# A change to a kernel

A Trainium2 kernel in Tile. Each change is traced through the code before it is run; then its result is given, and at the end why.

## The inputs

From the reference program:

~~~python
D_MODEL = 1024
BATCH = 1
SEQ = 512
DEPTH = 1
DEC_BATCH = 8
DEC_SEQ = 1
PAST_LEN = 1024
PAGE_SIZE = 128
SSM_W = D_MODEL // 2
SSM_GROUP = 16
SSM_GROUPS = SSM_W // SSM_GROUP
SSM_STATE = 64
HEAD_DIM = 64
N_HEADS = (D_MODEL - SSM_W) // HEAD_DIM
KV_HEADS = 2
Q_PER_KV = N_HEADS // KV_HEADS
NSA_W = N_HEADS * HEAD_DIM
MIX_W = SSM_W + NSA_W
KV_W = KV_HEADS * HEAD_DIM
CMP_BLOCK = 32
CMP_STRIDE = 16
CMP_HID = 2 * HEAD_DIM
SLC_BLOCK = 64
TOP_N = 16
N_LOCAL_BLOCKS = 2
WINDOW = 512
Q_BLOCK = 128
ROPE_THETA = 500000.0
ROPE_DIM = HEAD_DIM // 4
RMS_EPS = 1e-6
NEG_INF = -1e30
IN_W = 2 * SSM_W + 2 * NSA_W + 6 * KV_W + 3 * N_HEADS
IN_SPLITS = (SSM_W, 2 * SSM_W, 2 * SSM_W + NSA_W, 2 * SSM_W + 2 * NSA_W, 2 * SSM_W + 2 * NSA_W + 6 * KV_W)
kernel_name = 'hymba_s5_nsa_decode_step'
~~~

The reference program's inputs, by name, type and shape:

~~~text
x_prompt: float32 [1, 512, 1024]
x_sample: float32 [8, 1, 1024]
cache_kv: float32 [1, 80, 128, 4, 2, 64]
cache_win: float32 [1, 8, 512, 2, 2, 64]
state_ssm_re: float32 [1, 8, 32, 64]
state_ssm_im: float32 [1, 8, 32, 64]
page_table: int32 [8, 8]
norm_w: float32 [1, 1024]
w_in: float32 [1, 1024, 2840]
gate_b: float32 [1, 8, 3]
q_norm_w: float32 [1, 64]
k_norm_w: float32 [1, 3, 64]
cmp_pe: float32 [1, 2, 32, 64]
cmp_w1: float32 [1, 2, 2048, 128]
cmp_b1: float32 [1, 2, 128]
cmp_w2: float32 [1, 2, 128, 64]
ssm_lam_re: float32 [1, 32, 64]
ssm_lam_im: float32 [1, 32, 64]
ssm_log_step: float32 [1, 32]
ssm_b_re: float32 [1, 32, 64, 16]
ssm_b_im: float32 [1, 32, 64, 16]
ssm_c_re: float32 [1, 32, 16, 64]
ssm_c_im: float32 [1, 32, 16, 64]
ssm_d: float32 [1, 512]
w_glu: float32 [1, 512, 1024]
w_out: float32 [1, 1024, 1024]
~~~

## The kernel

This version passes the check below. Parts that the changes do not touch are left out, as marked.

~~~python
import math
from contextlib import ExitStack
import concourse.bass as bass
import concourse.tile as tile
from concourse import mybir
from concourse._compat import with_exitstack
F32 = mybir.dt.float32
F32R = mybir.dt.float32r
BF16 = mybir.dt.bfloat16
I32 = mybir.dt.int32
AF = mybir.ActivationFunctionType
ALU = mybir.AluOpType
AX = mybir.AxisListType
AFTER = mybir.DependencyInfo(mybir.DependencyClass.Sync, mybir.DependencyReason.DATA)
PSUM = bass.MemoryType.PSUM
# ... lines 16 to 36 left out
):
    nc = tc.nc
    G, T = nc.gpsimd, nc.tensor
# ... lines 40 to 50 left out
    V, S = PsumFirst(nc.vector), PsumFirst(nc.scalar)
# ... lines 52 to 62 left out
    def pt_(name, cols=1024, dt=F32, parts=128):
        return big.tile([parts, cols], dt, tag="P", name=nm(name), bufs=NP)
# ... lines 65 to 68 left out
    def st(shape, name, dt=F32, bufs=1, tag=None):
        n = nm(name)
        return sm.tile(shape, dt, tag=tag or n, name=n, bufs=bufs)
# ... lines 72 to 80 left out
    def pb(use):
        tag = ROUTE[use]
        return psum.tile([128, 512], F32, tag=tag, name=nm(tag), bufs=BANKS[tag])
# ... lines 84 to 87 left out
        T.matmul(out, ah, bh, start=start, stop=False, skip_group_check=True)
        T.matmul(out, al, bh, start=False, stop=False, skip_group_check=True)
        T.matmul(out, ah, bl, start=False, stop=stop, skip_group_check=True)
# ... lines 91 to 131 left out
        for _ in range(n):
# ... lines 133 to 181 left out
        tiles = []
# ... lines 183 to 224 left out
    def row_table(i):
# ... lines 226 to 230 left out
        if i % 2:
            S.copy(rsT[:, 128 * i - 128:128 * i + 128], pr[0][:, 128 * i - 128:128 * i + 128])
        return (c_,)
    xsT = st([128, 64], "xsT", tag="xsT")
    def sample_scale():
# ... lines 236 to 239 left out
        V.tensor_tensor(xsT.rearrange("p (k n) -> p k n", n=8), p[:, 0:64].rearrange("p (k n) -> p k n", n=8),
                        nwT.unsqueeze(2).to_broadcast([128, 8, 8]), op=ALU.mult)
        return (i_,)
    def sample_split():
        for kp in range(4):
            dst = h3(hTh[kp])[:, :, 512:520]
            p3 = xsT[:, 16 * kp:16 * kp + 16].rearrange("p (k n) -> p k n", n=8)
            S.copy(dst, p3)
            i_ = V.tensor_tensor(h3(hTl[kp])[:, :, 512:520], p3, dst.bitcast(F32), op=ALU.subtract)
# ... lines 249 to 263 left out
    with ExitStack() as s_:
        for i_ in tail:
            s_.enter_context(tc.issue_after(i_.ins))
        Wu.append(prep(256))
    last["x"] = last["split"]
    def chan_mm(W, evac_b, evac_a, first=False):
        A = pb("a")
        if first:
            for k in range(8):
                for c2 in range(2):
                    csl = slice(128 * c2, 128 * c2 + 128)
# ... lines 275 to 278 left out
            for k in range(8):
                for c2 in range(2):
                    csl = slice(128 * c2, 128 * c2 + 128)
# ... lines 282 to 285 left out
        for c2 in range(2):
            csl = slice(128 * c2, 128 * c2 + 128)
# ... lines 288 to 301 left out
    def u_mm(wc, W):
        ts = [k3("uT", 528) for _ in range(2)]
# ... lines 304 to 314 left out
        for c2 in range(2):
# ... lines 316 to 322 left out
            U.append(tv)
# ... lines 324 to 332 left out
    identb = st([128, 128], "identb", BF16)
    with tc.issue_after(last["x"].ins):
        V.tensor_copy(identb, ident)
    identr = st([128, 128], "identr", F32R)
    with tc.issue_after(last["x"].ins):
        V.tensor_copy(identr, ident)
    causb = st([128, 128], "causb", BF16)
    with tc.issue_after(last["x"].ins):
        V.tensor_copy(causb, cst[:, C_CAUS:C_CAUS + 128])
    cmaskb = st([128, 4, 32], "cmaskb", BF16)
    with tc.issue_after(last["x"].ins):
        V.tensor_copy(cmaskb.rearrange("p a b -> p (a b)"), cst[:, C_CMASK:C_CMASK + 128])
    kvt = [big.tile([128, 768], F32, tag="kv", name=f"kvt{i}", bufs=5) for i in range(4)]
    kvs = big.tile([8, 768], F32, tag="kv", name="kvs", bufs=5)
# ... lines 347 to 354 left out
    def put(i, c, src, copy):
        n, kv_, qk_ = rowset(i)
        if c < 2:
            copy(qk_[:, 256 * c:256 * c + 256], src[:, 0:256])
            return
        kd = c - 2
        copy(kv_[:, 256 * kd:256 * kd + 256], src[:, 0:256])
# ... lines 362 to 366 left out
    def qkv_prep(c):
        n = QKV[c][1]
        pz = pb("ph")
        def use(raw, k0, nk):
            for k in range(k0, k0 + nk):
                q = k % 4
                T.matmul(pz[32 * q:32 * q + 8, :n], xsT[:, 8 * k:8 * k + 8], raw[:, k - k0], start=(k < 4), stop=(k >= 4),
                         skip_group_check=True, tile_position=(0, 32 * q))
        W = prep(*QKV[c], use=use)
        zs = k3("zs", n, 8)
        S.copy(zs, pz[0:8, :n])
        for q in range(1, 4):
            V.tensor_tensor(zs, pz[32 * q:32 * q + 8, :n], zs, op=ALU.add)
        put(4, c, zs, S.copy)
        return W
    def qkv_mm(c, W):
        n = QKV[c][1]
        for i in range(4):
            tsl = slice(128 * i, 128 * i + 128)
# ... lines 386 to 393 left out
    with tc.issue_after(last["x"].ins):
        V.tensor_copy(lsb.rearrange("p (a n) -> p a n", n=64), ls.unsqueeze(2).to_broadcast([16, 2, 64]))
# ... lines 396 to 416 left out
    def exp_exact(out, x, n, r):
# ... lines 418 to 420 left out
        V.tensor_scalar(n, n, MAGIC, None, op0=ALU.subtract)
# ... lines 422 to 424 left out
        V.tensor_scalar(n, n, 127.0, 8388608.0, op0=ALU.add, op1=ALU.mult)
# ... lines 426 to 429 left out
        V.scalar_tensor_tensor(out, out, 1.0, pw2.bitcast(F32), op0=ALU.add, op1=ALU.mult)
    exp_exact(dt_, spT[:, 34:50], t1, t2)
    V.tensor_tensor(nr, lr, dt_, op=ALU.mult)
    V.tensor_tensor(ang, li, dt_, op=ALU.mult)
    exp_exact(mag, nr, t1, t2)
    V.tensor_scalar(t2, ang, 1.0 / (2 * pi), MAGIC, op0=ALU.mult, op1=ALU.add)
    V.tensor_scalar(t2, t2, MAGIC, None, op0=ALU.subtract)
# ... lines 437 to 442 left out
    V.tensor_scalar(ur, t1, 1536.0, None, op0=ALU.add)
    V.tensor_scalar(ur, ur, 1536.0, None, op0=ALU.subtract)
    V.tensor_tensor(ui, t1, ur, op=ALU.subtract)
# ... lines 446 to 448 left out
    S.activation(cs, t2, AF.Sin, bias=hpi, scale=-1.0)
# ... lines 450 to 454 left out
    UW = [st([128, 16, NE], "UW", bufs=2, tag="Ssl") for _ in range(2)]
    gk = lambda t: t.rearrange("p (g k) -> p g k", k=NE)
    th_, tn = k2("th", 16 * NE), k2("tn", 16 * NE)
    kb = kk8.unsqueeze(1).to_broadcast([128, 16, NE])
    V.tensor_tensor(gk(th_), ur.unsqueeze(2).to_broadcast([128, 16, NE]), kb, op=ALU.mult)
    V.tensor_scalar(tn, th_, 1.0 / (2 * pi), MAGIC, op0=ALU.mult, op1=ALU.add)
    V.tensor_scalar(tn, tn, MAGIC, None, op0=ALU.subtract)
# ... lines 462 to 464 left out
    V.tensor_tensor(gk(tn), ui.unsqueeze(2).to_broadcast([128, 16, NE]), kb, op=ALU.mult)
    V.tensor_tensor(th_, th_, tn, op=ALU.add)
# ... lines 467 to 469 left out
    S.activation(UW[0].rearrange("p g k -> p (g k)"), tn, AF.Sin, bias=hpi, scale=-1.0)
    V.tensor_tensor(ar, mag, cs, op=ALU.mult)
    V.tensor_tensor(ai, mag, sn, op=ALU.mult)
    V.tensor_tensor(den, lr, lr, op=ALU.mult)
    V.tensor_tensor(t1, li, li, op=ALU.mult)
    V.tensor_tensor(den, den, t1, op=ALU.add)
    V.reciprocal(den, den)
    V.tensor_scalar(nr, ar, 1.0, None, op0=ALU.subtract)
    V.tensor_tensor(t1, nr, lr, op=ALU.mult)
    V.tensor_tensor(t2, ai, li, op=ALU.mult)
    V.tensor_tensor(t1, t1, t2, op=ALU.add)
    V.tensor_tensor(fr, t1, den, op=ALU.mult)
    V.tensor_tensor(t1, ai, lr, op=ALU.mult)
    V.tensor_tensor(t2, nr, li, op=ALU.mult)
    V.tensor_tensor(t1, t1, t2, op=ALU.subtract)
    V.tensor_tensor(fi, t1, den, op=ALU.mult)
    def cmul(eng, orr, oi, xr, xi, yr, yi, s1, s2):
        eng.tensor_tensor(s1, xr, yr, op=ALU.mult)
        eng.tensor_tensor(s2, xi, yi, op=ALU.mult)
        eng.tensor_tensor(orr, s1, s2, op=ALU.subtract)
# ... lines 490 to 499 left out
    bc = lambda t, e, n: t[:, e:e + 1].to_broadcast([128, n, 16])
# ... lines 501 to 503 left out
    V.tensor_tensor(mag8, mag, mag, op=ALU.mult)
    V.tensor_tensor(mag8, mag8, mag8, op=ALU.mult)
    V.tensor_tensor(mag8, mag8, mag8, op=ALU.mult)
    CTr, CTi, CNi = part_of(16, 16), part_of(16, 16), st([128, 16, 16], "CNi", tag="CNi")
    for src, ct_ in ((c_re, CTr), (c_im, CTi)):
# ... lines 509 to 514 left out
        for g2 in range(2):
            S.copy(ct_[64 * g2:64 * g2 + 64], pv[:, :, g2, :])
    V.tensor_scalar(CNi, CTi, -1.0, None, op0=ALU.mult)
    br_t, bi_t = k2("br", 256), k2("bi", 256)
# ... lines 519 to 522 left out
    cmul(V, bbr, bbi, g3(br_t), g3(bi_t), fr.unsqueeze(2).to_broadcast([128, 16, 16]),
         fi.unsqueeze(2).to_broadcast([128, 16, 16]), g3(k2("bs", 256)), g3(k2("bs", 256)))
# ... lines 525 to 542 left out
    with tc.issue_after(last["x"].ins):
        V.tensor_tensor(Dm[96:128].rearrange("p (g c) -> p g c", c=16), Dm[96:128].rearrange("p (g c) -> p g c", c=16),
                        cst[96:128, C_DM:C_DM + 16].unsqueeze(1).to_broadcast([32, 32, 16]), op=ALU.mult)
    def ssm_tables(sq):
        gs = slice(4 * sq, 4 * sq + 4)
        P_ = pt_("P")
# ... lines 549 to 551 left out
        def pw4(t, e0):
            return t[:, e0:e0 + 8, gs].rearrange("p e g -> p g e").unsqueeze(3).to_broadcast([128, 4, 8, 16])
        def c4(t):
            return t[:, gs].unsqueeze(2).to_broadcast([128, 4, 8, 16])
        V.tensor_tensor(v4(pt1), pw4(pwr, 1), c4(bbr), op=ALU.mult)
        V.tensor_tensor(v4(pt2), pw4(pni, 1), c4(bbi), op=ALU.mult)
        V.tensor_tensor(Pr, pt1, pt2, op=ALU.add)
        V.tensor_tensor(v4(pt1), pw4(pwr, 1), c4(bbi), op=ALU.mult)
        V.tensor_tensor(v4(pt2), pw4(pwi, 1), c4(bbr), op=ALU.mult)
        V.tensor_tensor(Pi, pt1, pt2, op=ALU.add)
        for g2 in range(2):
            sl = slice(64 * g2, 64 * g2 + 64)
            S.copy(cb[sl, 0, :, g2, :], CTr[sl, gs])
            S.copy(cb[sl, 1, :, g2, :], CNi[sl, gs])
        WX = pt_("WX")
        for a in range(2):
# ... lines 568 to 570 left out
            S.copy(WX[:, 512 * a:512 * a + 512], p)
        p = pb("tr")
        for a in range(2):
            for gp in range(4):
                T.matmul(p[32 * gp:32 * gp + 32, 0:128], cb[:, a, gp].rearrange("p a c -> p (a c)"),
                         P_[:, 512 * a + 128 * gp:512 * a + 128 * gp + 128], start=(a == 0), stop=(a == 1),
                         skip_group_check=True, tile_position=(0, 32 * gp))
        ktt = k1("ktt")
        S.copy(ktt, p[:, 0:128])
# ... lines 580 to 583 left out
        S.copy(k3_, p[:, :128].rearrange("p (g c) -> p g c", c=16))
# ... lines 585 to 587 left out
        WY = pt_("WY")
        w1_, w2_ = k2("wt"), k2("wt")
        V.tensor_tensor(v4(w1_), pw4(pwr, 0), c4(CTr), op=ALU.mult)
        V.tensor_tensor(v4(w2_), pw4(pni, 0), c4(CTi), op=ALU.mult)
        V.tensor_tensor(WY[:, 0:512], w1_, w2_, op=ALU.add)
        V.tensor_tensor(v4(w1_), pw4(pni, 0), c4(CTr), op=ALU.mult)
        V.tensor_tensor(v4(w2_), pw4(pwr, 0), c4(CNi), op=ALU.mult)
        V.tensor_tensor(WY[:, 512:1024], w1_, w2_, op=ALU.add)
        E = k2("E").rearrange("p (a g k) -> p a g k", a=2, k=64)
        for a in range(2):
            S.copy(E[:, a, :, 0:32], UW[a][:, gs, 0:32])
        es = k2("es").rearrange("p (b a g k) -> p b a g k", b=2, a=2, k=32)
        for b in range(2):
            V.tensor_tensor(es[:, b], E[:, :, :, 0:32], UW[b][:, gs, 32:33].unsqueeze(1).to_broadcast([128, 2, 4, 32]), op=ALU.mult)
        V.tensor_tensor(E[:, 0, :, 32:64], es[:, 0, 0], es[:, 1, 1], op=ALU.subtract)
        V.tensor_tensor(E[:, 1, :, 32:64], es[:, 0, 1], es[:, 1, 0], op=ALU.add)
        return WX, WY, E
    def ssm_run(sq, tabs):
        gs = slice(4 * sq, 4 * sq + 4)
        WX, WY, E = tabs
        S.copy(coef.rearrange("p (g k) -> p g k", k=64)[:, :, 1:64], mag8[:, gs].unsqueeze(2).to_broadcast([128, 4, 63]))
        X = k2("Xc", 576).rearrange("p (a g n) -> p a g n", a=2, n=72)
        for a in range(2):
            p = pb("ac")
            for gp in range(4):
                for g2 in range(2):
                    T.matmul(p[64 * g2:64 * g2 + 64, 72 * gp:72 * gp + 72],
                             WX[:, 512 * a + 128 * gp + 64 * g2:512 * a + 128 * gp + 64 * g2 + 64],
                             U[sq][:, 2 * gp + g2, 8:80], start=(gp == 0), stop=(gp == 3), skip_group_check=True,
                             tile_position=(0, 64 * g2))
            S.copy(X[:, a], p[:, :288].rearrange("p (g n) -> p g n", n=72))
        ga = pt_("ga")
# ... lines 620 to 622 left out
        ebc = lambda a: E[:, a:a + 1].to_broadcast([128, 2, 4, 64])
        V.tensor_tensor(A, X[:, :, :, 0:64], ebc(0), op=ALU.mult)
        V.tensor_tensor(C, X[:, :, :, 0:64], ebc(1), op=ALU.mult)
        V.tensor_tensor(A[:, 0], A[:, 0], C[:, 1], op=ALU.add)
        V.tensor_tensor(A[:, 1], A[:, 1], C[:, 0], op=ALU.subtract)
        TT = pt_("TT")
# ... lines 629 to 632 left out
        V.tensor_tensor(A, B, ebc(0), op=ALU.mult)
        V.tensor_tensor(C, B, ebc(1), op=ALU.mult)
        HB = k2("HB", 584).rearrange("p (a g n) -> p a g n", a=2, n=73)
        S.copy(HB[:, :, :, 0:9], h09[:, :, :, gs].rearrange("p a b g -> p a g b"))
        for a, op in enumerate((ALU.subtract, ALU.add)):
            V.tensor_tensor(HB[:, a, :, 9:73], A[:, a], C[:, 1 - a], op=op)
        S.copy(hfin[:, :, gs], HB[:, :, :, 72])
        S.copy(hs[:, :, :, gs], X[:, :, :, 64:72].rearrange("p a g b -> p a b g"))
        ysb = ga[:, 0:576]
        py = [pb("tr"), pb("tr")]
        for gp in range(4):
            for b in range(2):
                for g2 in range(2):
                    sl = slice(64 * g2, 64 * g2 + 64)
                    for c in range(2):
                        o = 512 * b + 128 * gp + 64 * c
                        T.matmul(py[g2][64 * c:64 * c + 64, 72 * gp:72 * gp + 72], WY[sl, o:o + 64], HB[sl, b, gp, 0:72],
                                 start=(gp == 0 and b == 0), stop=False, skip_group_check=True, tile_position=(64 * g2, 64 * c))
        for gp in range(4):
            for g2 in range(2):
                for c in range(2):
                    T.matmul(py[g2][64 * c:64 * c + 64, 72 * gp:72 * gp + 72], TT[:, 512 * c + 2 * gp + g2:512 * c + 512:8],
                             U[sq][:, 2 * gp + g2, 0:72], start=False, stop=True, skip_group_check=True,
                             tile_position=(0, 64 * c))
        for g2 in range(2):
            S.copy(ysb.rearrange("p (a b n) -> p a b n", b=2, n=72)[:, :, g2, :],
# ... lines 659 to 665 left out
    def ssm_states():
        h1 = k2("h1").rearrange("p (z a b g) -> p z a b g", z=2, a=2, g=16)
        for z, t in enumerate((ar, ai)):
            V.tensor_tensor(h1[:, z], h0, t.unsqueeze(1).unsqueeze(1).to_broadcast([128, 2, 8, 16]), op=ALU.mult)
        V.tensor_tensor(hs, hs, h1[:, 0], op=ALU.add)
        V.tensor_tensor(hs[:, 0], hs[:, 0], h1[:, 1, 1], op=ALU.subtract)
        V.tensor_tensor(hs[:, 1], hs[:, 1], h1[:, 1, 0], op=ALU.add)
        p = pb("tr")
        for part in range(2):
            T.transpose(p[:16, 128 * part:128 * part + 128], hfin[:, part, :], ident)
            T.transpose(p[:, 256 + 128 * part:384 + 128 * part], hs[:, part].rearrange("p b g -> p (b g)"), ident)
# ... lines 677 to 680 left out
        for part, dp, dsm in ((0, sre_p, sre_s), (1, sim_p, sim_s)):
            nc.sync.dma_start(dp[0, 0].rearrange("(a c) n -> a (c n)", c=2), hfo[:, 128 * part:128 * part + 128])
            nc.sync.dma_start(dsm[0].rearrange("b (a c) n -> (b a) (c n)", c=2), hso[:, 128 * part:128 * part + 128])
    def norm_rope(i, keys):
        n, kv_, q_ = rowset(i)
        if keys:
            src = kv_.rearrange("p (k v n) -> p k v n", v=2, n=128)[:, :, 0, :]
            hd, h, sh = src.rearrange("p k (g d) -> p k g d", g=2), 6, (n, 3, 2)
            nw_ = nw4[:n, 1:4].unsqueeze(2).to_broadcast([n, 3, 2, 64])
            e = lambda t: t.rearrange("p (k g) d -> p k g d", g=2)
            bc = lambda t: t.unsqueeze(1).unsqueeze(1).to_broadcast([n, 3, 2, 8])
        else:
            src = q_
            hd, h, sh = src.rearrange("p (h d) -> p h d", d=64), 8, (n, 8)
            nw_ = nw4[:n, 0:1].to_broadcast([n, 8, 64])
            e = lambda t: t
            bc = lambda t: t.unsqueeze(1).to_broadcast([n, 8, 8])
        sq = k3("sq", 64 * h, n)
        S.activation(sq.rearrange("p (k n) -> p k n", n=128) if keys else sq, src, AF.Square)
        V.tensor_tensor(hd, hd, nw_, op=ALU.mult)
        rs = st([n, 14], "rsq", bufs=2, tag=f"rsq{n}")[:, 0:h]
        V.tensor_reduce(rs, sq.rearrange("p (h d) -> p h d", d=64), axis=AX.X, op=ALU.add)
# ... lines 703 to 706 left out
        rb = e(rs.unsqueeze(2)) if keys else rs.unsqueeze(2)
        V.tensor_tensor(hd, hd, rb.to_broadcast([*sh, 64]), op=ALU.mult)
# ... lines 709 to 712 left out
        V.tensor_tensor(x1, r_[0], r_[1], op=ALU.subtract)
# ... lines 714 to 724 left out
    sg = [[ht("sg"), ht("sg")] for _ in range(2)]
    sgv = lambda j, ct: sg[j][ct // 2][:, 512 * (ct % 2):512 * (ct % 2) + 512]
    sgS = [st([128, 4, 8], "sgS") for _ in range(2)]
# ... lines 728 to 732 left out
    def gate_mm(i, W):
        j, wc = i // 2, i % 2
        def evac_b(c2, B):
            V.tensor_tensor(sgv(j, 2 * wc + c2)[:, 256:512], B[:, 0:256], rsT[:, 256:512], op=ALU.mult)
            S.copy(sgS[j][:, 2 * wc + c2], B[:, 256:264])
        def evac_a(A):
            V.tensor_tensor(sg[j][wc].rearrange("p (c n) -> p c n", c=2)[:, :, 0:256], A,
                            rsT[:, 0:256].unsqueeze(1).to_broadcast([128, 2, 256]), op=ALU.mult)
        yield from chan_mm(W, evac_b, evac_a)
    def silu2(z, th):
        S.activation(th, z, AF.Tanh, scale=0.5)
        V.scalar_tensor_tensor(z, th, 1.0, z, op0=ALU.add, op1=ALU.mult)
# ... lines 745 to 758 left out
    def dense():
# ... lines 760 to 787 left out
        Wg.append(gate_prep(1))
# ... lines 789 to 791 left out
        Wg.append(gate_prep(2))
# ... lines 793 to 796 left out
        Wg.append(gate_prep(3))
        norm_rope(2, False)
        norm_rope(3, False)
        yield 1
        run(gate_mm(2, Wg[2]))
        yield 1
        run(gate_mm(3, Wg[3]))
    u_mm(0, Wu[0])
    merge((dense(), 10), (ssm_all(), 12))
    QB = st([128, 4, 2, 32], "QB", tag="CNi")
    V.memset(QB, 0.0)
    KN = st([128, 2, 8], "KN")
    p = pb("tr")
    qsv = k3("qsv", 512, 8).rearrange("p (r g d) -> p r g d", r=4, g=2)
    V.tensor_copy(qsv, qsr.rearrange("p (g r d) -> p r g d", g=2, d=64))
    for r in range(4):
        T.transpose(p[:, 8 * r:8 * r + 8], qsv[:, r].rearrange("p g d -> p (g d)"), ident[:8, :8])
    for kd in range(2):
        T.transpose(p[:, 32 + 8 * kd:40 + 8 * kd], kvs[:, 256 * (kd + 1):256 * (kd + 1) + 128], ident[:8, :8])
    qv = p[:, 0:32].rearrange("p (r a b) -> p a b r", r=4, b=2)
    for g in range(2):
        for b2 in range(2):
            V.tensor_copy(QB[64 * g:64 * g + 64, :, b2, 4 * g:4 * g + 4], qv[64 * g:64 * g + 64, :, b2, :])
# ... lines 820 to 833 stand in the diff
            S.copy(ks[:, kd, :, 0], kz)
# ... lines 835 to 842 stand in the diff
            p = pb("qk")
            for kd in range(2):
                for a in range(2):
                    T.transpose(p[:, 256 * a + 128 * kd:256 * a + 128 * kd + 128].bitcast(F32R),
                                ks[:, kd, g, a].rearrange("p e d -> p (e d)"), identr)
            for a in range(2):
                S.copy(KTv(g, a)[:, :, 128 * i:128 * i + 128],
                              p[:, 256 * a:256 * a + 256].rearrange("p (k n) -> p k n", n=128))
            yield 1
    yTh, yTl, wg = [], [], []
    mixS = st([128, 8, 8], "mixS", tag="xsT")
    def load_y():
        for q in range(4):
            raw = k2("yT", 520)
            nc.sync.dma_start(raw, scr_y[128 * q:128 * q + 128])
            if q % 2 == 0:
                yTh.append(ht("yTh", 1040, F32R))
                yTl.append(ht("yTl", 1040, F32R))
            sl = slice(520 * (q % 2), 520 * (q % 2) + 520)
            split(yTh[q // 2][:, sl], yTl[q // 2][:, sl], raw)
    def glu_prep(ct):
        raw, hi, lo = pt_("wg"), ht("wgh", 1024, F32R), ht("wgl", 1024, F32R)
        rv = raw.rearrange("p (k a n) -> p k a n", a=2, n=128)
# ... lines 866 to 870 left out
    def glu(ct, hi, lo):
        y = lambda t, k, a, n: t[k // 2][:, 520 * (k % 2) + a:520 * (k % 2) + a + n]
        nat = sgv(0, ct).rearrange("p (k t) -> p t k", t=8)
        for n, t0 in ((264, 0), (256, 4)):
            A = [None, None]
            bank = pb("glu")
            for a in (1, 0):
                if n == 264 and a == 0:
                    bank = pb("glu")
                A[a] = bank[:, 256 * a:256 * a + 256] if n == 256 else bank[:, 0:264]
                for k in range(4):
                    wsl = slice(256 * k + 128 * a, 256 * k + 128 * a + 128)
# ... lines 883 to 893 left out
    def load_w1(tile_):
        r = [[tile_("W1r") for _ in range(2)] for _ in range(2)]
# ... lines 896 to 906 left out
    def gelu2(out, pin, n, bias):
        xb, x2 = k3("gx"), k3("gx2")
        for kd in range(2):
            S.activation(xb[:, n * kd:n * kd + n], pin(kd), AF.Identity, bias=bias[:, kd:kd + 1])
        xx, yy = xb[:, :2 * n], x2[:, :2 * n]
        S.activation(yy, xx, AF.Square)
        V.tensor_scalar(yy, yy, 0.044715, 1.0, op0=ALU.mult, op1=ALU.add)
        V.tensor_tensor(yy, yy, xx, op=ALU.mult)
        S.activation(yy, yy, AF.Tanh, scale=GC)
        V.scalar_tensor_tensor(out, yy, 1.0, xx, op0=ALU.add, op1=ALU.mult)
    kcT = st([128, 2, 2, 32], "kcT", F32R)
    vbd = st([128, 2, 4, 64], "vbd", tag="Dm")
    W1h = [[None] * 2 for _ in range(2)]
    W1l = [[None] * 2 for _ in range(2)]
    def compress_prompt():
# ... lines 922 to 930 left out
        XPv = [k2("XP", 528).rearrange("p (j n) -> p j n", n=66) for _ in range(2)]
        for kd in range(2):
            V.tensor_copy(XPv[kd][:, :, 64:66], peT[:, 16 * kd:16 * kd + 16].rearrange("p (a j) -> p j a", j=8))
        ch = pt_("ch")
# ... lines 935 to 945 left out
        for kd in range(2):
            for jp in range(8):
                for a in range(2):
                    for c in range(2):
                        o = 128 * jp + 64 * c
                        T.matmul(ph[64 * c:64 * c + 64, 65 * kd:65 * kd + 65], W1r[kd][a][:, o:o + 64], XPv[kd][:, jp, a:a + 65],
                                 start=(kd == 0 and jp == 0 and a == 0), stop=(jp == 7 and a == 1), skip_group_check=True,
                                 tile_position=(0, 64 * c))
# ... lines 954 to 957 left out
        V.memset(vbd, 0.0)
        pk = pb("cmp")
        for e in range(2):
            T.matmul(pk[64 * e:64 * e + 64, 0:64], w2[:, 0, :], hidp[:, 0:64], start=True, stop=True, tile_position=(0, 64 * e))
        kcs = k1("kcs", 64)
        S.mul(kcs, pk[:, 0:64], 0.5)
        V.tensor_copy(kcT[:, :, 0, :], kcs.rearrange("p (g c) -> p g c", g=2))
        V.tensor_tensor(kcT[:, :, 1, :], kcs.rearrange("p (g c) -> p g c", g=2), kcT[:, :, 0, :].bitcast(F32), op=ALU.subtract)
        pk = pb("cmp")
        for r in range(4):
            for g in range(2):
                T.matmul(pk[32 * r:32 * r + 32, 64 * g:64 * g + 64], hidp[:, 64 + 32 * g:64 + 32 * g + 32], w2[:, 1, :],
                         start=(g == 0), stop=(g == 1), skip_group_check=True, tile_position=(0, 32 * r))
        for r in range(4):
            sl = slice(32 * r, 32 * r + 32)
            S.mul(vbd[sl, :, r, :], pk[sl, 0:128].rearrange("p (g d) -> p g d", g=2), 0.5)
        yield 1
    sg4 = [t.rearrange("p (r n) -> p r n", n=512) for t in sg[1]]
    after_qk, after_pv = [], []
    def attention(i):
        n = 128 * (i + 1)
        qsl = slice(128 * i, 128 * i + 128)
        den_ = st([128, 3, 8], "den", bufs=2, tag="den")
        cf = st([128, 8, 3], "cf", bufs=2, tag="cf")
# ... lines 982 to 989 stand in the diff
        V.tensor_reduce(pcs, pc.rearrange("p (h a c) -> p h c a", a=2, c=32), axis=AX.X, op=ALU.add)
        mxc = st([128, 8], "mxc", bufs=2, tag="mxc")
        V.tensor_reduce(mxc, pcs, axis=AX.X, op=ALU.max)
        V.tensor_tensor(pcs, pcs, mxc.unsqueeze(2).to_broadcast([128, 8, 32]), op=ALU.subtract)
        S.activation(pcs, pcs, AF.Exp)
        V.tensor_reduce(den_[:, 0, :], pcs, axis=AX.X, op=ALU.add)
        pcT = k2("pcT", 256)
        def gated(g, oT):
            hs_ = slice(4 * g, 4 * g + 4)
            cg = cf[:, hs_, :]
            V.reciprocal(den_[:, :, hs_], den_[:, :, hs_])
            V.tensor_tensor(cg, gates[:, i, :].rearrange("p (h k) -> p h k", k=3)[:, hs_], den_.rearrange("p k h -> p h k")[:, hs_],
                            op=ALU.mult)
            if i == 0:
                V.tensor_scalar(cg[:, :, 0:1], cg[:, :, 0:1], cst[:, C_OK:C_OK + 1], None, op0=ALU.mult)
            p2 = pb("p2")
            for r in range(4):
                T.transpose(p2[:, 128 * r:128 * r + 128], oT[:, 128 * r:128 * r + 128], ident)
            pcv = pb("pcv")
            T.matmul(pcv[:, 0:256], pcT[:, 128 * g:128 * g + 128], vbd[:, g].rearrange("p r d -> p (r d)"), start=True, stop=True)
            tt = k2("tt").rearrange("p (r b d) -> p r b d", b=2, d=64)
            V.tensor_tensor(tt, p2.rearrange("p (r b d) -> p r b d", b=2, d=64),
                            cg[:, :, 1:3].unsqueeze(3).to_broadcast([128, 4, 2, 64]), op=ALU.mult)
            ov = onorm.rearrange("p (r g d) -> p r g d", g=2, d=64)[:, :, g, :]
            V.tensor_tensor(ov, pcv[:, 0:256].rearrange("p (r d) -> p r d", d=64),
                            cg[:, :, 0:1].to_broadcast([128, 4, 64]), op=ALU.mult)
            G.tensor_tensor(ov, ov, tt[:, :, 0, :], op=ALU.add)
            G.tensor_tensor(ov, ov, tt[:, :, 1, :], op=ALU.add)
            if g == 1:
                after_pv.append(mixed)
        def mixed():
            p = pb("mixed")
            for r in range(4):
                T.transpose(p[:, 128 * r:128 * r + 128], onorm[:, 128 * r:128 * r + 128], ident)
            for hf in range(2):
                o = sg4[hf][:, :, qsl]
                V.scalar_tensor_tensor(o, p[:, 256 * hf:256 * hf + 256].rearrange("p (r n) -> p r n", n=128), 0.5, o,
# ... lines 1027 to 1050 stand in the diff
                else:
                    wg.append(glu_prep(0))
            if g == 0:
                p = pb("pcT")
                for g_ in range(2):
                    T.transpose(p[:, 128 * g_:128 * g_ + 128], pcs[:, 4 * g_:4 * g_ + 4].rearrange("p r c -> p (r c)"), ident)
                S.copy(pcT, p[:, 0:256])
            if after_qk:
                after_qk.pop()()
                yield 1
            po = pb("po")
            behind = []
            for kt in range(i + 2):
                if kt <= i:
                    pTs = []
                    for br in range(2):
                        p = pb("pT")
                        for r in range(4):
                            T.transpose(p[:, 128 * r:128 * r + 128], P[r][:, br, 128 * kt:128 * kt + 128], ident)
                        pT = k2("pT")
                        pTs.append((pT, S.copy(pT, p)))
                    behind.append(pTs)
                if kt:
                    with tc.high_priority():
                        for br in range(2):
                            c0 = 256 * (1 + br) + 128 + 64 * g
                            mm = T.matmul(po[64 * br:64 * br + 64, :], kvt[kt - 1][:, c0:c0 + 64], behind[kt - 1][br][0],
                                          start=(kt == 1), stop=(kt == i + 1), tile_position=(0, 64 * br))
                            if br == 0:
# ... lines 1080 to 1083 left out
            last["att"] = S.copy(oT, po)
            while after_pv:
                after_pv.pop()()
            after_qk.append(lambda g=g, oT=oT: gated(g, oT))
# ... lines 1088 to 1092 left out
    def sample_setup():
        pn = pb("cmp")
        for pr_ in range(4):
            for b2 in range(2):
                T.matmul(pn[32 * b2:32 * b2 + 32, 2 * pr_:2 * pr_ + 2], QB[:, pr_, b2, :], KN[:, :, 2 * pr_ + b2], start=True,
                         stop=True, skip_group_check=True, tile_position=(0, 32 * b2))
        V.tensor_copy(snew, pn[0:64, 0:8])
        pg = pb("cmp")
        for pr_ in range(4):
            T.matmul(pg[0:64, 24 * pr_:24 * pr_ + 24], cst[:8, C_OHBT + 64 * pr_:C_OHBT + 64 * pr_ + 64], gates[:8, 4, :],
                     start=True, stop=True, skip_group_check=True)
        grow = k1("grow", 96, 64).rearrange("p (a k h) -> p a k h", k=3, h=8)
        V.tensor_tensor(grow, pg[0:64, 0:96].rearrange("p (a h k) -> p a k h", h=8, k=3),
                        cst[:64, C_OHH:C_OHH + 8].unsqueeze(1).unsqueeze(1).to_broadcast([64, 4, 3, 8]), op=ALU.mult)
        V.tensor_reduce(gr3, grow, axis=AX.X, op=ALU.add)
# ... lines 1108 to 1112 left out
        for kd in range(2):
            for n_ in ("h", "l"):
                XT[kd, n_] = st([128, 2, 258], "XT", F32R, tag="U", bufs=4)
                with tc.issue_after(last["nr"].ins):
                    V.memset(XT[kd, n_][:, :, 256:258].bitcast(F32), 0.0)
    def gather_pair(pr_, out):
        Vs = [ht("Vs") for _ in range(2)]
        Vs = [t.rearrange("p (j n) -> p j n", n=128) for t in Vs]
        Ssl = st([128, 513], "Ssl", bufs=2, tag="Ssl")
# ... lines 1122 to 1128 left out
        def load(jq):
            pk2 = pb("gpk")
            gts[jq] = []
            for b2 in range(2):
                gt_ = ld("kvg")
                G.indirect_dma_start(out=gt_, out_offset=None, in_=ckv,
                                     in_offset=bass.IndirectOffsetOnAxis(ap=idx[:, 2 * pr_ + b2, jq:jq + 1], axis=0))
# ... lines 1136 to 1143 left out
                gts[jq].append(xr_)
            kT = k2("kT")
            kTs.append((kT, (S.copy if jq % 2 else V.tensor_copy)(kT, pk2)))
        def transposed(jq, kd):
# ... lines 1148 to 1154 left out
            S.copy(xh[:, :, 0:256], p3)
            V.tensor_tensor(xl[:, :, 0:256], p3, xh[:, :, 0:256].bitcast(F32), op=ALU.subtract)
        def scores(jq):
            pS1 = pb("gs")
            with tc.high_priority():
                for j in range(2):
                    for b2 in range(2):
                        o = 64 * j + 32 * b2
                        mm = T.matmul(pS1[o:o + 32, 0:256], QB[:, pr_, b2, :], kTs[jq - 1 + j][0][:, 256 * b2:256 * b2 + 256],
                                      start=True, stop=True, skip_group_check=True, tile_position=(0, o))
# ... lines 1165 to 1167 left out
        def products(jq, kd):
            xh, xl = XT[kd, "h"], XT[kd, "l"]
            for part in range(3):
                for e in range(2):
                    wsl = slice(128 * (4 * e + jq), 128 * (4 * e + jq) + 128)
                    for a in range(2):
                        T.matmul(ph3[:, kd], (W1l if part == 1 else W1h)[kd][a][:, wsl], (xl if part == 2 else xh)[:, e, a:a + 256],
                                 start=(jq == 0 and kd == 0 and part == 0 and e == 0 and a == 0),
                                 stop=(jq == 3 and part == 2 and e == 1 and a == 1), skip_group_check=True)
                if part:
# ... lines 1178 to 1193 left out
    def window_scores(pr_, out):
# ... lines 1195 to 1199 left out
        Swn = st([128, 257], "Swn", bufs=1, tag="h0")
        kTs = []
        for b2 in range(2):
# ... lines 1203 to 1206 left out
            S.copy(kT, p)
            kTs.append(kT)
        pw = pb("win")
        for a in range(2):
            for b2 in range(2):
                o = 64 * a + 32 * b2
                T.matmul(pw[o:o + 32, 0:256], QB[:, pr_, b2, :], kTs[b2][:, 256 * a:256 * a + 256], start=True, stop=True,
                         skip_group_check=True, tile_position=(0, o))
# ... lines 1215 to 1220 left out
    def finish_pair(pr_, gat, win):
        (Vs, Ssl, hid), (Swn, wv) = gat, win
        rmx = st([64, 3], "rmx", bufs=2, tag="rmx")
        rden = st([64, 3], "rden", bufs=2, tag="rden")
        pk = pb("fin")
        for g in range(2):
            T.matmul(pk[64 * g:64 * g + 64, 0:128], w2[:, 0, :], hid[:, 128 * g:128 * g + 128], start=True, stop=True,
                     tile_position=(0, 64 * g))
# ... lines 1229 to 1232 left out
        for b2 in range(2):
            T.matmul(pk[32 * b2:32 * b2 + 32, 0:63], QB[:, pr_, b2, :], kc[:, 64 * b2:64 * b2 + 63], start=True, stop=True,
                     skip_group_check=True, tile_position=(0, 32 * b2))
        V.tensor_reduce(rmx[:, 0:1], pk[0:64, 0:63], axis=AX.X, op=ALU.max, negate=True)
        Scm = k1("Scm", 64, 64)
        V.memset(Scm[:, 63:64], 0.0)
        S.activation(Scm[:, 0:63], pk[0:64, 0:63], AF.Exp, bias=rmx[:, 0:1], accum_out=rden[:, 0:1])
        yield 1
        pk = pb("fin")
        for g in range(2):
            T.matmul(pk[:, 64 * g:64 * g + 64], hid[:, 256 + 128 * g:256 + 128 * g + 128], w2[:, 1, :],
                     start=(g == 0), stop=(g == 1), skip_group_check=True)
# ... lines 1245 to 1252 left out
        rc0 = st([64, 1], "rc0", bufs=2, tag="rc0")
        V.reciprocal(rc0, rden[:, 0:1])
        V.tensor_scalar(pcn, Scm, rc0, None, op0=ALU.mult)
        pi_ = pb("fin")
        for a in range(2):
            T.matmul(pi_[64 * a:64 * a + 64, 0:64], cst[:64, C_GRP:C_GRP + 64], pcn, start=True, stop=True,
                     skip_group_check=True, tile_position=(0, 64 * a))
        pim = k1("pim", 64)
        S.copy(pim, pi_[:, 0:64])
# ... lines 1262 to 1265 left out
        V.tensor_reduce(imp, pim.rearrange("p (b j) -> p b j", j=4), axis=AX.X, op=ALU.add)
        V.tensor_tensor(imp[:, 1:16], imp[:, 1:16], pim.rearrange("p (b j) -> p b j", j=4)[:, 0:15, 3], op=ALU.add)
        V.tensor_reduce(mn[:, 0:1], imp[:, 1:15], axis=AX.X, op=ALU.min)
# ... lines 1269 to 1271 left out
        V.tensor_reduce(mn[:, 1:2], tie, axis=AX.X, op=ALU.max)
# ... lines 1273 to 1275 left out
        V.tensor_tensor(s4, s4, tie.unsqueeze(1).unsqueeze(3).to_broadcast([128, 4, 16, 8]), op=ALU.add)
        nmx, sm_ = [st([128, 2], "nmx", bufs=4, tag="nmx") for _ in range(2)]
        V.tensor_reduce(nmx[:, 0:1], Ssl, axis=AX.X, op=ALU.max, negate=True)
        V.tensor_reduce(nmx[:, 1:2], Swn, axis=AX.X, op=ALU.max, negate=True)
# ... lines 1280 to 1282 left out
        S.activation(Ssl, Ssl, AF.Exp, bias=nmx[:, 0:1], accum_out=sm_[:, 0:1])
        S.activation(Swn, Swn, AF.Exp, bias=nmx[:, 1:2], accum_out=sm_[:, 1:2])
        V.tensor_copy(rden[:, 1:3], sm_[64:128])
        V.tensor_tensor(rden[:, 1:3], rden[:, 1:3], sm_[0:64], op=ALU.add)
        en = st([64, 2], "en", bufs=2, tag="en")
        V.tensor_copy(en[:, 0:1], Ssl[0:64, 512:513])
        V.tensor_copy(en[:, 1:2], Swn[0:64, 256:257])
        rc = st([64, 3], "rc", bufs=2, tag="rc")
# ... lines 1291 to 1294 left out
        V.tensor_tensor(pnw_, cst[:64, C_OHB + 8 * pr_:C_OHB + 8 * pr_ + 8].unsqueeze(1).to_broadcast([64, 2, 8]),
                        en.unsqueeze(2).to_broadcast([64, 2, 8]), op=ALU.mult)
# ... lines 1297 to 1307 left out
        S.copy(pT0, p)
# ... lines 1309 to 1315 left out
        S.copy(pT1[:, 0:320], p[:, 0:320])
# ... lines 1317 to 1319 left out
        todo = [[] for _ in range(4)]
        for b2 in range(2):
            for j in range(8):
                o = 128 * (2 * (j // 4) + j % 2) + 64 * (j // 2 % 2) + 32 * b2
                todo[2 * b2 + j % 2].append((pT0[:, o:o + 32], Vs[b2][:, j]))
            for r in range(4):
                o = 128 * (r % 2) + 64 * (r // 2) + 32 * b2
                todo[2 * b2 + r % 2].append((pT1[:, o:o + 32], wv[:, b2, r]))
            todo[2 * b2].append((pT1[:, 256 + 32 * b2:288 + 32 * b2], vc))
            for kd in range(2):
                c0, o = 384 + 256 * kd, 320 + 64 * kd + 32 * b2
                todo[2 * b2 + 1].append((pT1[0:8, o:o + 32], kvs[:, c0:c0 + 128]))
        for j in range(8):
            for q in range(4):
                if j < len(todo[q]):
                    T.matmul(pO[32 * q:32 * q + 32, 0:128], todo[q][j][0], todo[q][j][1], start=(j == 0), stop=(j == len(todo[q]) - 1),
                             skip_group_check=True, tile_position=(0, 32 * q))
        Osb = k1("Osb")
        S.copy(Osb, pO[:, 0:128])
# ... lines 1339 to 1341 left out
        for g in range(2):
            sl = slice(64 * g, 64 * g + 64)
            bs = slice(2 * pr_, 2 * pr_ + 2)
# ... lines 1345 to 1354 left out
    ys = pt_("ys", 1024, F32, 8)
    def wo_load(q):
        W = [None] * 2
        for half in (1, 0):
            raw = pt_("wo") if q < 2 else ld("wo")
# ... lines 1360 to 1364 left out
    def wo_sample(q, W):
        pz = pb("ph")
        for half in range(2):
            raw = W[half][2]
            for k4 in range(4):
                T.matmul(pz[32 * k4:32 * k4 + 8, 0:256], mixS[:, 4 * half + k4], raw[:, 256 * k4:256 * k4 + 256], start=(half == 0),
                         stop=(half == 1), skip_group_check=True, tile_position=(0, 32 * k4))
# ... lines 1372 to 1374 left out
    def wo_mm(q, W, i2):
        sl = slice(256 * q, 256 * q + 256)
        parts = 2 if (q, i2) == (3, 1) else 1
        n = 2 // parts
        for h in range(parts):
            i0 = 2 * i2 + h
            rows = slice(128 * i0, 128 * (i0 + n))
            acc = pb("wo")[:, 0:256 * n]
            xr = k2("xr", 256 * n).rearrange("p (i n) -> p i n", i=n)
            nc.sync.dma_start(xr, x_prompt[0, rows, sl].rearrange("(i p) n -> p i n", p=128))
            for b in range(n):
                i = i0 + b
                for kn, k in enumerate((4, 5, 6, 7, 0, 1, 2, 3)):
                    msl = slice(512 * (k % 2) + 128 * i, 512 * (k % 2) + 128 * i + 128)
                    wsl = slice(256 * (k % 4), 256 * (k % 4) + 256)
# ... lines 1390 to 1392 left out
            nc.sync.dma_start(y_prompt[0, rows, sl].rearrange("(i p) n -> p i n", p=128), xr)
# ... lines 1394 to 1406 left out
    gat, win = [[] for _ in range(4)], [[] for _ in range(4)]
    def sample_pair(pr_):
        g = gather_pair(pr_, gat[pr_])
        f = finish_pair(pr_ - 1, gat[pr_ - 1], win[pr_ - 1]) if pr_ else iter(())
        for i_, _ in enumerate(g):
# ... lines 1412 to 1417 left out
    def prompt():
# ... lines 1419 to 1429 left out
        for i in range(4):
            if i < 3:
                wg.append(glu_prep(i + 1))
# ... lines 1433 to 1451 left out
    for q in range(4):
        wo_sample(q, W[q])
        if q < 2:
            W.append(wo_load(q + 2))
# ... lines 1456 to 1499 left out
def kernel(**inputs):
# ... lines 1501 to 1507 left out
    for name, a in [(n, inputs[n]) for n in _INS] + [("constants", _constants())]:
        a = _np.ascontiguousarray(a)
        arrays[f"in_{name}_dram"] = a
        args.append(nc.dram_tensor(f"in_{name}_dram", a.shape, _mybir.dt.from_np(a.dtype), kind="ExternalInput").ap())
    for i, (shape, dtype) in enumerate(_OUTS):
        dt = _mybir.dt.from_np(_np.dtype(dtype))
        args.append(nc.dram_tensor(f"out_{i}_dram", shape, dt, kind="ExternalOutput").ap())
# ... lines 1515 to 1518 left out
~~~

## The check

Each version is built for the chip and then run in the instruction-level simulator with its race detector on. The run must end, and the outputs must be finite and agree with the reference within bounds. A version can fail by a data race, a semaphore race, a deadlock, NaN or inf, wrong values, a read of memory that it has not written, or a refusal by the build. The simulator fills memory that was never written with NaN and refuses most reads of bytes that still belong to an earlier tile. Tile gives a tile its slot at its first write; tiles of one tag take their slots in the order in which the code first writes them, while other ready work may be reordered; a deadlock over slots is found when the kernel is built.

## Change 1, to the kernel above

~~~diff
--- before.py
+++ after.py
@@ -820,14 +820,13 @@
     V.tensor_copy(KN.rearrange("p k b -> p (k b)"), p[:, 32:48])
     QT = [[ht("QT", 1024, F32R) for _ in range(2)] for _ in range(2)]
     KT = [[ht("KT", 1024, F32R) for _ in range(2)] for _ in range(2)]
-    QTv = lambda g, r: QT[g][r // 2][:, 512 * (r % 2):512 * (r % 2) + 512]
+    QTv = lambda g, r, a: QT[g][a][64 * (r % 2):64 * (r % 2) + 64, 512 * (r // 2):512 * (r // 2) + 512]
     KTv = lambda g, a: KT[g][a].rearrange("p (k n) -> p k n", k=2)
     def qk_tile(i):
         _, kv_, q_ = rowset(i)
-        qs = pt_("qs", 1024, F32R).rearrange("p (h a d) -> p h a d", a=2, d=64)
-        qh = q_.rearrange("p (h d) -> p h d", d=64)
-        S.copy(qs[:, :, 0, :], qh)
-        V.tensor_tensor(qs[:, :, 1, :], qh, qs[:, :, 0, :].bitcast(F32), op=ALU.subtract)
+        qs = pt_("qs", 1024, F32R)
+        S.copy(qs[:, 0:512], q_)
+        V.tensor_tensor(qs[:, 512:1024], q_, qs[:, 0:512].bitcast(F32), op=ALU.subtract)
         ks = pt_("ks", 1024, F32R).rearrange("p (k g a e d) -> p k g a e d", k=2, g=2, a=2, d=64)
         for kd in range(2):
             kz = kv_[:, 256 * kd + 256:256 * kd + 384].rearrange("p (g d) -> p g d", g=2).unsqueeze(2).to_broadcast([128, 2, 2, 64])
@@ -835,8 +834,10 @@
             V.tensor_tensor(ks[:, kd, :, 1], kz, ks[:, kd, :, 0].bitcast(F32), op=ALU.subtract)
         for g in range(2):
             p = pb("qk")
-            for r in range(4):
-                T.transpose(p[:, 128 * r:128 * r + 128].bitcast(F32R), qs[:, 4 * g + r].rearrange("p a d -> p (a d)"), identr)
+            for a in range(2):
+                for h in range(2):
+                    o = 512 * a + 256 * g + 128 * h
+                    T.transpose(p[:, 256 * a + 128 * h:256 * a + 128 * h + 128].bitcast(F32R), qs[:, o:o + 128], identr)
             for hf in range(2):
                 S.copy(QT[g][hf].rearrange("p (h n) -> p h n", n=512)[:, :, 128 * i:128 * i + 128],
                        p[:, 256 * hf:256 * hf + 256].rearrange("p (h n) -> p h n", n=128))
@@ -982,8 +983,13 @@
         onorm = k2("onorm")
         pc = pb("pc")
         pc4 = pc.rearrange("p (h a c) -> p h a c", a=2, c=32)
-        for h in range(8):
-            T.matmul(pc4[:, h], QTv(h // 4, h % 4)[:, qsl], kcT[:, h // 4], start=(h == 0), stop=False, skip_group_check=True)
+        for h in range(0, 8, 2):
+            for a in range(2):
+                for e in range(2):
+                    g, r, rows = h // 4, h % 4 + e, slice(64 * e, 64 * e + 64)
+                    T.matmul(pc4[:, h + e] if a == 0 else pc4[:, h + e, 0], QTv(g, r, a)[:, qsl],
+                             kcT[rows, g] if a == 0 else kcT[rows, g, 0], start=(h == 0 and a == 0 and e == 0), stop=False,
+                             skip_group_check=True, tile_position=(64 * e, 0))
         T.matmul(pc4[:, :, 0], identb, cmaskb[:, i:i + 1, :].to_broadcast([128, 8, 32]), start=False, stop=True,
                  skip_group_check=True)
         pcs = k2("pcs", 256).rearrange("p (h c) -> p h c", c=32)
@@ -1027,24 +1033,30 @@
                                        op0=ALU.mult, op1=ALU.mult)
         for g in range(2):
             P = []
-            for r in range(4):
-                mx = st([128, 2], "mx", bufs=4, tag="mx")
-                pS = []
+            for h in range(2):
+                mx = [st([128, 2], "mx", bufs=4, tag="mx") for _ in range(2)]
+                prv = [pt_("P").rearrange("p (b n) -> p b n", b=2) for _ in range(2)]
                 for brs in ([slice(0, 2)] if n <= 256 else [slice(0, 1), slice(1, 2)]):
                     m = brs.stop - brs.start
-                    bank = pb("S").rearrange("p (b n) -> p b n", b=m)[:, :, :n]
-                    for a in range(2):
-                        T.matmul(bank, QTv(g, r)[:, qsl], KTv(g, a)[:, brs, :n], start=(a == 0), stop=False, skip_group_check=True)
-                    T.matmul(bank[:, :, n - 128:n], identb, causb.unsqueeze(1).to_broadcast([128, m, 128]), start=False, stop=True,
-                             skip_group_check=True)
-                    pS += [bank[:, b] for b in range(m)]
-                    V.tensor_reduce(mx[:, brs], bank, axis=AX.X, op=ALU.max, negate=True)
-                prv = pt_("P").rearrange("p (b n) -> p b n", b=2)
-                for br in range(2):
-                    S.activation(prv[:, br, :n], pS[br], AF.Exp, bias=mx[:, br:br + 1],
-                                 accum_out=den_[:, 1 + br, 4 * g + r:4 * g + r + 1])
-                P.append(prv)
-                yield 1
+                    banks = [pb("S").rearrange("p (b n) -> p b n", b=m)[:, :, :n] for _ in range(2)]
+                    for part in range(3):
+                        for e in range(2):
+                            T.matmul(banks[e], QTv(g, 2 * h + e, int(part == 1))[:, qsl],
+                                     KTv(g, int(part == 2))[64 * e:64 * e + 64, brs, :n], start=(part == 0), stop=False,
+                                     skip_group_check=True, tile_position=(64 * e, 0))
+                    for e in range(2):
+                        T.matmul(banks[e][:, :, n - 128:n], identb, causb.unsqueeze(1).to_broadcast([128, m, 128]), start=False,
+                                 stop=True, skip_group_check=True)
+                    for e in range(2):
+                        V.tensor_reduce(mx[e][:, brs], banks[e], axis=AX.X, op=ALU.max, negate=True)
+                        for br in range(brs.start, brs.stop):
+                            o = 4 * g + 2 * h + e
+                            S.activation(prv[e][:, br, :n], banks[e][:, br - brs.start], AF.Exp, bias=mx[e][:, br:br + 1],
+                                         accum_out=den_[:, 1 + br, o:o + 1])
+                    yield 1
+                if n <= 256:
+                    yield 1
+                P += prv
             if i == 3:
                 if g == 0:
                     load_y()
~~~

### Trace

1. Hunks in order.
 - `QTv` takes a third index `a`. It now returns 64 partitions (`64 * (r % 2)`) of `QT[g][a]`, column half `r // 2`.
 - `qs` (tag "P") becomes flat: high parts in 0:512, low parts in 512:1024.
 - The four q transposes per `g` now read `o = 512*a + 256*g + 128*h` and write `p` at `256*a + 128*h`, one "qk" bank.
 - The compressed scores in bank `pc` go from 8 matmuls of 128 rows to 16 of 64 rows with `tile_position=(64 * e, 0)`.
 - The S loop runs over head pairs. It takes two "S" banks per step, two `mx`, two `P` tiles and three products per head. The yields move.

2. Layout of `qs`. `q_` has 512 columns, head x at 64x. For g=1, h=1, a=0, o = 384, so columns 384:512 hold heads 6 and 7. After the transpose head 6 is on partitions 0-63 and head 7 on 64-127. `p` columns 256a+128h go through the unchanged copy (`hf` acts as a) to `QT[g][a]` columns 512h+128i. `QTv(1, 2, 0)` reads rows 0-63, columns 512:1024, which is head 6. `QTv(1, 3, 0)` reads rows 64-127, head 7. The last low case, g=1, a=1, h=1, has o = 896 and ends at 1024, inside the tile. Every byte read has a writer under the same index.

3. Does K match on both row halves? `ks` is laid out `(k g a e d)`, with `kz` broadcast over e, and the transpose takes `ks[:, kd, g, a]` as `(e d)`. Both 64-row halves of `KT[g][a]` therefore hold the same K. `KTv(...)[64 * e:64 * e + 64, ...]` starts on the same partition as `QTv(g, 2h+e, ...)`, which is 64e, and `tile_position` agrees. For `kcT`, `pk[64 * e:64 * e + 64, 0:64]` is written for e=0,1 from the same operands, so both halves are equal too.

4. Are the products complete? In S, part 0 is Qhi·Khi. Part 1 is Qlo·Khi, since `int(part == 1)` selects a=1. Part 2 is Qhi·Klo. The old code also had Qlo·Klo, a second-order term of the split. In `pc`, a=0 gives Qhi against `kcT[rows, g]`, high and low, 64 columns. a=1 gives Qlo against the high 32 columns into `pc4[:, h + e, 0]`. The later reduce over the a axis sums both. The dropped term is again low times low, so the values hold to split precision.

5. Accumulation flags in S. Each of `banks[0]` and `banks[1]` gets `start=(part == 0)`, which clears only its own bank. The causal mask adds with `start=False` and closes with stop. In `pc`, only h=0, a=0, e=0 starts. Every later first write finds its columns' bits clear and overwrites; the a=1 write finds them set and adds. In queue order the flags are sound.

6. Could slots run out? As written, the old code for n > 256 held two S banks in `pS` until both branches were reduced. The new code also holds two, and reads both before the next pair is written. `mx` has 4 buffers and two are taken per h. Live `P` tiles peak at four per g, as before. Yields per g: n <= 256 gives 2·(1+1)=4; n > 256 gives 2·2=4; the old count was 4. `NP` and `BANKS` are left out, but demand does not grow on the printed lines.

7. Row tiles in S. For h=0, part 0, e=0 runs on array rows 0-63 into `banks[0]`, and e=1 runs on rows 64-127 into `banks[1]`. These may overlap in time but go to two separate PSUM tiles, hence separate banks. The mask matmul uses all 128 rows, so it shares array rows with either half and is not a disjoint tile beside them. No conflict is found here. The later `tensor_reduce` and `activation` read a bank whose writers Tile waits for.

8. Row tiles in `pc`. The first trip issues:
 - h=0, a=0, e=0: rows 0-63, `pc4[:, 0]`, bytes 0-255 of the bank.
 - h=0, a=0, e=1: rows 64-127, `pc4[:, 1]`, bytes 256-511 of the same bank.
 - then a=1, e=0 (bytes 0-127) and a=1, e=1 (bytes 256-383).
 A middle trip, h=4, writes heads 4 and 5; the last, h=6, ends at byte 2047. `pc = pb("pc")` is one [128, 512] fp32 tile, one bank. The output has 128 partitions (`qsl` is 128 columns), so each write covers all four quadrants.

9. What separates neighbours e=0 and e=1? The Trainium skill on TensorE says matmuls on distinct row groups run concurrently, starting about 4 ns apart. Its PSUM page says that different row tiles may not access one bank at the same time, that software must keep them apart, and that disjoint columns do not help: error at 4 or more fp32 columns. Here the writes are 64 and 32 columns wide. Starting and finishing in program order does not stop their streams overlapping.

10. Does Tile add a wait? For two TensorE instructions it gives queue order only, which is exactly insufficient across row tiles. No semaphore, full-row matmul or other engine stands between e=0 and e=1. The mask over `pc4[:, :, 0]` comes only after all 16. The old loop used 128 contraction rows for every head, so each matmul occupied every row group and this pair could not exist.

11. Is there such a pattern elsewhere in the kernel? The SSM output uses `tile_position=(64 * g2, 64 * c)` with `py[g2]`, a separate bank per row tile. The new S loop does likewise with `banks[e]`. Only `pc` mixes row halves in one bank.

12. Weighing. Layout, products, flags and slots close. The `pc` conflict is on every `attention(i)`, from its second matmul, independent of scheduler choices. The queue-ordered values would be right, so a value failure is less likely than a report of the bank conflict. A build refusal of the 64-row F32R form is not supported by any printed line. The forecast is a PSUM bank race in `pc`; the remaining doubt is whether the detector models row tiles.

Verdict before the run: it fails with a data race (chance of passing: 13 in 100).

### Result

The version failed with a data race.

~~~text
PsumBankConflict: PSUM bank conflict (core 0): PE WRITE(a470_3262) and the earlier PE WRITE(a470_3262) both use PSUM bank 5, partitions 0-31, and nothing orders them: the earlier instruction is PE instruction #1755 and engine PE is only synchronized with PE instructions through #1726. PSUM collision: two Tensor Engine matmuls from different row tiles (stationary operands at SBUF partitions 0 and 64, tiling mode 64x128) write the same PSUM bank quadrant (partitions 0-127 and 0-127) without ordering. The PE array runs different row tiles of one tiling mode concurrently; on trn2 this is NRT error 1004 (PSUM_COLLISION) at 4 or more fp32 columns per matmul and silently wrong sums at 1-2 columns.
Prior Instruction I-3263 :  PE Matmult out=[dt.float32@a470_3262_set:[[512, 128], [1, 64]]] in=[dt.float32r@kcT370_2756_set:[[128, 64], [1, 64]], dt.float32r@QT358_2742_set:[[1024, 64], [1, 128]]] start_tensor_calc=True stop_tensor_calc=False tile_size=(64, 128) tile_position=(0, 0) 
Current Instruction I-3264 :  PE Matmult out=[dt.float32@a470_3262_set+64:[[512, 128], [1, 64]]] in=[dt.float32r@kcT370_2756_set+8192:[[128, 64], [1, 64]], dt.float32r@QT358_2742_set+65536:[[1024, 64], [1, 128]]] start_tensor_calc=False stop_tensor_calc=False tile_size=(64, 128) tile_position=(64, 0) 
~~~

## Trying a fix

Steps 8 to 10 already found it: I-3263 (`tile_position=(0, 0)`) and I-3264 (`tile_position=(64, 0)`, output at +64) are the e=0 and e=1 writes of `pc4[:, h + e]` in bank 5, unordered past #1726. Each row half needs its own bank, as `banks[e]` has.

~~~diff
--- before.py
+++ after.py
@@ -982,17 +982,19 @@
         cf = st([128, 8, 3], "cf", bufs=2, tag="cf")
         onorm = k2("onorm")
-        pc = pb("pc")
-        pc4 = pc.rearrange("p (h a c) -> p h a c", a=2, c=32)
+        pc = [pb("S")[:, 0:256] for _ in range(2)]
+        pc4 = [t.rearrange("p (h a c) -> p h a c", a=2, c=32) for t in pc]
         for h in range(0, 8, 2):
             for a in range(2):
                 for e in range(2):
                     g, r, rows = h // 4, h % 4 + e, slice(64 * e, 64 * e + 64)
-                    T.matmul(pc4[:, h + e] if a == 0 else pc4[:, h + e, 0], QTv(g, r, a)[:, qsl],
-                             kcT[rows, g] if a == 0 else kcT[rows, g, 0], start=(h == 0 and a == 0 and e == 0), stop=False,
+                    T.matmul(pc4[e][:, h // 2] if a == 0 else pc4[e][:, h // 2, 0], QTv(g, r, a)[:, qsl],
+                             kcT[rows, g] if a == 0 else kcT[rows, g, 0], start=(h == 0 and a == 0), stop=False,
                              skip_group_check=True, tile_position=(64 * e, 0))
-        T.matmul(pc4[:, :, 0], identb, cmaskb[:, i:i + 1, :].to_broadcast([128, 8, 32]), start=False, stop=True,
-                 skip_group_check=True)
+        for e in range(2):
+            T.matmul(pc4[e][:, :, 0], identb, cmaskb[:, i:i + 1, :].to_broadcast([128, 4, 32]), start=False, stop=True,
+                     skip_group_check=True)
         pcs = k2("pcs", 256).rearrange("p (h c) -> p h c", c=32)
-        V.tensor_reduce(pcs, pc.rearrange("p (h a c) -> p h c a", a=2, c=32), axis=AX.X, op=ALU.add)
+        for e in range(2):
+            V.tensor_reduce(pcs[:, e:8:2], pc[e].rearrange("p (h a c) -> p h c a", a=2, c=32), axis=AX.X, op=ALU.add)
         mxc = st([128, 8], "mxc", bufs=2, tag="mxc")
         V.tensor_reduce(mxc, pcs, axis=AX.X, op=ALU.max)
~~~

Even and odd heads go to separate live tiles, hence separate banks, each opened by its own start and closed by its own mask. The reduce puts bank e at heads e, e+2, e+4 and e+6, so `pcs` keeps its order. Two "S" tiles at once are no more than the score loop already holds, and both are read before any yield. The remaining risks are slot order on the left-out route of "S" and a fault in the score loop that the stop hid. Chance of passing: 84 in 100.

The patched version passed the check.

The run confirms that one bank per row half removes the conflict and that the two "S" tiles find slots on the left-out route; it was not run on a chip. The patch cures the fault: the row tiles may still overlap, now in separate banks. It takes two `pb("S")` tiles in place of one `pb("pc")` tile and adds a second mask matmul and a second reduce; which tags the two names route to is left out. The reindexed reduce and mask were tested only together with the bank split.

## Why change 1 failed

The rule stands in the Trainium skill's PSUM page: different row tiles of one tiling mode may not access one bank × quadrant at the same time, disjoint columns included, and software must order them. Tile gives two TensorE instructions queue order only. Before the change each head's matmul contracted over all 128 rows, so there was one row tile. On a chip the skill's measurement, at four or more columns, gives error 1004 (not run here).

The trace in hindsight. Steps 8 to 10 decided it: one bank, two row halves, queue order only. Recounted and holding: bytes 0-255 and 256-511 for the first pair, 0-127 and 256-383 for a=1, o = 384 and 896 in `qs`, 16 matmuls before the mask, four yields per `g` on either side of n = 256. Step 6 leaned on left-out `NP` and `BANKS`, though its claim that peak demand does not grow holds on printed lines. The first result settles the doubt left in step 12: the detector does model row tiles. Step 11 named `banks[e]` as safe; the patched version keeps that arrangement and passes, in agreement. The low-times-low term of step 4 stays dropped in the patched version, which met the value bounds.

To carry over. When matmuls of one tiling mode run in different row tiles, for example with `tile_position=(64 * e, 0)`, check that no two row tiles write the same PSUM bank and quadrant unless a wait or an explicit drain orders the writes. A bank for each row tile is the simple way; disjoint columns and TensorE queue order do not separate them.
